# A change to a kernel

A Trainium2 kernel in raw Bass. Each change is traced through the code before it is run; then its result is given, and at the end why.

## The inputs

From the reference program:

~~~python
D_MODEL = 1024
BATCH = 1
SEQ = 256
DEPTH = 2
CHUNK = 64
N_MIXERS = 2
N_SSM_LAYERS = (DEPTH + N_MIXERS - 1) // N_MIXERS
N_ATTN_LAYERS = DEPTH // N_MIXERS
SSM_GROUP = 16
SSM_GROUPS = D_MODEL // SSM_GROUP
SSM_STATE = 64
DT_MIN = 1e-3
DT_MAX = 1e-1
DIFF_HEAD_DIM = 64
DIFF_HEADS = D_MODEL // (2 * DIFF_HEAD_DIM)
V_HEAD_DIM = 2 * DIFF_HEAD_DIM
ROPE_THETA = 10000.0
Q_BLOCK = 128
N_EXPERT_GROUPS = 4
EXPERTS_PER_GROUP = 8
TOP_K = 2
D_EXPERT = D_MODEL // 4
EPS = 1e-6
kernel_name = "hybrid_s5_diffattn_hiermoe_stream"
_drawn_inputs = setup_inputs
def setup_inputs(seed: int = 0) -> dict:
    key = jax.random.key(seed)
    ks = jax.random.split(key, 32)
    f32 = jnp.float32
    def nrm(k, shape, scale):
        return jax.random.normal(k, shape, f32) * scale
    NA, NB, L = N_SSM_LAYERS, N_ATTN_LAYERS, DEPTH
    G, P, HG = SSM_GROUPS, SSM_STATE, SSM_GROUP
    NG, NE, F = N_EXPERT_GROUPS, EXPERTS_PER_GROUP, D_EXPERT
    D = D_MODEL
    n_idx = jnp.arange(P, dtype=f32)
    return {
        'x': nrm(ks[0], (BATCH, SEQ, D), 1.0),
        'norm_mix_g': 1.0 + nrm(ks[1], (L, D), 0.02),
        'norm_ffn_g': 1.0 + nrm(ks[2], (L, D), 0.02),
        'final_norm_g': 1.0 + nrm(ks[3], (D,), 0.02),
        'ssm_w_in': nrm(ks[4], (NA, D, D), D ** -0.5),
        'ssm_lam_re': -0.5 + nrm(ks[5], (NA, G, P), 0.01),
        'ssm_lam_im': math.pi * n_idx + nrm(ks[6], (NA, G, P), 0.01),
        'ssm_log_dt': jax.random.uniform(ks[7], (NA, G), f32, math.log(DT_MIN), math.log(DT_MAX)),
        'ssm_b_re': nrm(ks[8], (NA, G, P, HG), (0.5 / HG) ** 0.5),
        'ssm_b_im': nrm(ks[9], (NA, G, P, HG), (0.5 / HG) ** 0.5),
        'ssm_c_re': nrm(ks[10], (NA, G, HG, P), (0.5 / P) ** 0.5),
        'ssm_c_im': nrm(ks[11], (NA, G, HG, P), (0.5 / P) ** 0.5),
        'ssm_d': nrm(ks[12], (NA, D), 1.0),
        'ssm_w_glu': nrm(ks[13], (NA, D, 2 * D), D ** -0.5),
        'attn_w_qkv': nrm(ks[14], (NB, D, 3 * D), D ** -0.5),
        'attn_lambda_q1': nrm(ks[15], (NB, DIFF_HEAD_DIM), 0.1),
        'attn_lambda_k1': nrm(ks[16], (NB, DIFF_HEAD_DIM), 0.1),
        'attn_lambda_q2': nrm(ks[17], (NB, DIFF_HEAD_DIM), 0.1),
        'attn_lambda_k2': nrm(ks[18], (NB, DIFF_HEAD_DIM), 0.1),
        'attn_subln_g': 1.0 + nrm(ks[19], (NB, V_HEAD_DIM), 0.02),
        'attn_w_o': nrm(ks[20], (NB, D, D), D ** -0.5),
        'moe_w_router_group': nrm(ks[21], (L, D, NG), D ** -0.5),
        'moe_b_router_group': nrm(ks[22], (L, NG), 0.01),
        'moe_w_router_expert': nrm(ks[23], (L, D, NG, NE), D ** -0.5),
        'moe_b_router_expert': nrm(ks[24], (L, NG, NE), 0.01),
        'moe_w_gate': nrm(ks[25], (L, NG, NE, D, F), D ** -0.5),
        'moe_w_up': nrm(ks[26], (L, NG, NE, D, F), D ** -0.5),
        'moe_w_down': nrm(ks[27], (L, NG, NE, F, D), F ** -0.5),
    }
def setup_inputs(seed=0):
    import zlib
    import numpy as np
    out = dict(_drawn_inputs(seed))
    spreads = {}
    factors = {'final_norm_g': 3.013, 'ssm_lam_re': 8.0, 'attn_subln_g': 3.108}
    for name, (base, spread) in spreads.items():
        noise = np.random.default_rng([zlib.crc32(name.encode()), seed]).standard_normal(out[name].shape)
        drawn = base * np.exp(spread * noise) if base else spread * noise
        out[name] = __import__('jax').numpy.asarray(drawn.astype(out[name].dtype))
    for name, factor in factors.items():
        out[name] = (out[name] * factor).astype(out[name].dtype)
    return out
~~~

## The kernel

This version passes the check below. Parts that the changes do not touch are left out, as marked.

~~~python
import math
from contextlib import ExitStack
import numpy as np
import concourse.bass as bass
from concourse import mybir
F32 = mybir.dt.float32
I32 = mybir.dt.int32
BF16 = mybir.dt.bfloat16
ALU = mybir.AluOpType
ACT = mybir.ActivationFunctionType
AX = mybir.AxisListType
P = 128
D = 1024
T = 256
TT = T // P
KD = D // P
EPS = 1e-6
SB = 4
M = T // SB
PAIRS = 32
PC = 32
OCT = 8
SEG = 8
# ... lines 24 to 29 left out
NQ = E // QE
SLOTS = 32
# ... lines 32 to 36 left out
LATE = 8
SPLIT = 9
# ... lines 39 to 42 left out
C_ID = 0
# ... lines 44 to 46 left out
C_SLOT = C_MINUS + P // 2
C_SKIP = C_SLOT + T + SLOTS
# ... lines 49 to 53 left out
C_N = C_HALF + 2
def slot_plan():
    dense = range(6 * NQ, 6 * NQ + 16)
    order, used, plan = [(s, None) for s in TURNS] + [(SPLIT, None), (SPLIT1, None)], list(DENSE), []
    for i in range(2 * 6 * NQ + 8):
        at = next(n for n, (s, _) in enumerate(order) if not (s == LATE and i in dense) and not (s == SPLIT and i >= 6 * NQ) and not (s == SPLIT1 and i <= 6 * NQ + 16))
        if i == 6 * NQ + 16:
            at = next(n for n, (s, _) in enumerate(order) if s == LATE)
        if i == 6 * NQ + 17:
            at = next(n for n, (s, _) in enumerate(order) if s == SPLIT1)
# ... lines 64 to 82 left out
    for tt in range(TT):
# ... lines 84 to 89 left out
def spread(ap, axis, n):
    a = ap.unsqueeze(axis)
    shape = list(a.shape)
    shape[axis] = n
    return a.to_broadcast(shape)
def build(nc, a, out):
    with ExitStack() as ctx:
# ... lines 97 to 99 left out
        def sem(name):
            return ctx.enter_context(nc.semaphore(name))
        ring = sb("ring", [P, UNITS, UNIT])
        x = sb("x", [P, TT, D])
        xr = sb("xr", [P, TT, KD, P])
        hT = sb("hT", [P, KD, T])
        gains = sb("gains", [P, 2, D])
        con = sb("con", [P, C_N])
# ... lines 108 to 113 left out
        ps = ctx.enter_context(nc.psum_tensor("ps", [P, 8, 512], F32))
        ident = con[:, C_ID:C_ID + P]
        before = con[:, C_BEFORE:C_ONES].bitcast(BF16)
        ones = con[:, C_ONES:C_MINUS].bitcast(BF16)
        minus = con[:, C_MINUS:C_SLOT].bitcast(BF16)
        def part(off, n):
            return work[:, off:off + n]
        Fw = part(0, 4096).rearrange("p (r c) -> p r c", r=PAIRS)
        W2 = part(4096, 8192).rearrange("p (i r c) -> p i r c", i=2, r=PAIRS)
        X = part(12288, 64 * M).rearrange("p (i l r h) -> p i l r h", i=2, l=SEG, r=PAIRS)
        o = 12288 + 64 * M
        Pw = part(o, 3 * 5 * PAIRS).rearrange("p (i j r) -> p i j r", i=3, j=5)
        o += 480
        sc2 = part(o, 64).rearrange("p (i r) -> p i r", i=2)
        o += 64
        dcol = part(o, 8)
        o += 8
        act_y = part(o, 1024).rearrange("p (b s n) -> p b s n", b=2, s=SB)
        bb0 = part(o, 1024)
        o += 1024
        skip = part(o, 256).rearrange("p (q c) -> p q c", q=KD)
        o += 256
        drep = part(o, 128)
        o += 128
        assert o <= 18400
        U4 = gains[:].rearrange("p a n -> p (a n)").rearrange("p (r m) -> p r m", r=PAIRS)
        gT = part(0, 2048).rearrange("p (c t) -> p c t", c=KD)
        bb1 = xr[:, 1, :, :].rearrange("p k q -> p (k q)")
# ... lines 142 to 144 left out
        W1 = [v[:, 0:2048].rearrange("p (i r j c) -> p i r j c", i=2, r=OCT, j=SB) for v in (first_of, second_of)]
        W1T = [v[:, 2048:4096].rearrange("p (i r c) -> p i r c", i=2, r=OCT) for v in (first_of, second_of)]
        Bn = pre[:, 4096:5120].rearrange("p (i r c) -> p i r c", i=2, r=PAIRS)
        mu = pre[:, 11264:12032].rearrange("p (i n r) -> p i n r", i=3, n=SEG)
# ... lines 149 to 152 left out
        Xs = [pre[:, 6144 + 1024 * n:7168 + 1024 * n].rearrange("p (i r m) -> p i r m", i=2, r=OCT) for n in range(PAIRS // OCT)]
        t1 = pre[:, 10240:10752]
        lam = pre[0:32, 11264:12288].rearrange("p (n c) -> p n c", c=P)
        lam2 = work[0:32, 12352:13376].rearrange("p (n c) -> p n c", c=P)
# ... lines 157 to 163 stand in the diff
        sig = part(2048, 1024).rearrange("p (n c) -> p n c", n=2)
        GLU_AT = ((0, 3), (1, 2))
        GLU_OUT = (4, 6, 0, 2)
        GLU_ORDER = (0, 2, 1, 3)
        TURN_AT = {1: (4, 6), 2: (6, 4), 3: (0, 6)}
# ... lines 169 to 221 left out
        at = part(9216, 512)
# ... lines 223 to 233 left out
        s_d = sem("d_in")
        s_con, s_x, s_lam, s_bc, s_router, s_gain0, s_gains, s_gain, s_att = (
            sem(n) for n in ("con_in", "x_in", "lam_in", "bc_in", "router_in", "gain0_in", "gains_in", "gain_in", "att_in"))
        landed = [sem(f"landed{u}") for u in range(SLOTN)]
        out_done = sem("out_done")
        dstep, pstep = sem("dve_steps"), sem("pool_steps")
        squares, var_ready, root_ready, normed = (sem(n) for n in ("squares", "var_ready", "root_ready", "normed"))
        hT_psum, hT_ready, hT_late = sem("hT_psum"), sem("hT_ready"), sem("hT_late")
        g_psum, g_kept = sem("g_psum"), sem("g_kept")
        h_back, p0_ready, p1_ready, r1_done, r2_done = (sem(n) for n in ("h_back", "p0_ready", "p1_ready", "r1_done", "r2_done"))
        mixed = sem("mixed")
        dt_ready, er_ready, arg_ready, sin_ready = (sem(n) for n in ("dt_ready", "er_ready", "arg_ready", "sin_ready"))
        lam_ready, lam_psum, c_psum, c_ready = (sem(n) for n in ("lam_ready", "lam_psum", "c_psum", "c_ready"))
        cleared, half_clear, rest_clear, warm = sem("cleared"), sem("half_clear"), sem("rest_clear"), sem("warm")
        u_done, u4_ready, u4_late = sem("u_done"), sem("u4_ready"), sem("u4_late")
        w1_ready, w1_first, w2_ready, w1_turned, w1T_ready = (
            sem(n) for n in ("w1_ready", "w1_first", "w2_ready", "w1_turned", "w1T_ready"))
        part_ready = sem("part_ready")
# ... lines 252 to 257 stand in the diff
        logits_done, gate_sub, gate_exp, mask_ready, pos_done, cum_ready = (
            sem(n) for n in ("logits_done", "gate_sub", "gate_exp", "mask_ready", "pos_done", "cum_ready"))
        sel_ready, scw_ready, gathered, xg_low, xg_high = (
            sem(n) for n in ("sel_ready", "scw_ready", "gathered", "xg_low", "xg_high"))
        gate_done, gu_done, sil_ready, hid_ready, turned = (
            sem(n) for n in ("gate_done", "gu_done", "sil_ready", "hid_ready", "turned"))
        down_done, y0_ready, y1_ready, scat0, scat1 = (
            sem(n) for n in ("down_done", "y0_ready", "y1_ready", "scat0", "scat1"))
        back_ready, x_new, x_free = sem("back_ready"), sem("x_new"), sem("x_free")
        w_kept, hi_ready, rest_ready, mid_ready, split_ready = (
            sem(n) for n in ("w_kept", "hi_ready", "rest_ready", "mid_ready", "split_ready"))
        x_late, rope_ready = sem("x_late"), sem("rope_ready")
        qkv_done, qkv_kept, v_kept, qk_turned, qkT_ready = (
            sem(n) for n in ("qkv_done", "qkv_kept", "v_kept", "qk_turned", "qkT_ready"))
        lam_sum, lam_exp = sem("lam_sum"), sem("lam_exp")
        scores_done, peak_ready, exp_ready, att_ready, att_turned, attT_ready, av_done = (
            sem(n) for n in ("scores_done", "peak_ready", "exp_ready", "att_ready", "att_turned", "attT_ready", "av_done"))
        osq, ovar, oroot, o_ready, o_turned, oT_ready, wo_done = (
            sem(n) for n in ("osq", "ovar", "oroot", "o_ready", "o_turned", "oT_ready", "wo_done"))
        final_ready = sem("final_ready")
# ... lines 278 to 293 left out
        MOST = 2 * MAXPASS * NQ
# ... lines 295 to 298 left out
            return eng.value_load(cum[l][0:1, NQ + q + 1:NQ + q + 2], min_val=1, max_val=MOST)
        def passes_since(eng, q):
            return eng.value_load(cum[1][0:1, 17 + q:18 + q], min_val=0, max_val=MAXPASS * NQ)
        def qkv_bank(tt, c):
# ... lines 303 to 312 stand in the diff
            pr = slice(OCT * o + 4 * b, OCT * o + 4 * b + 4)
            for i in range(2):
                copy(X[:, i, 0, pr, 1:SEG], src[:, i, SEG - 1, :, 0:SEG - 1])
                ins = copy(X[:, i, 1:SEG, pr, :], src[:, i, 0:SEG - 1, :, :])
# ... lines 317 to 319 left out
        def _(sp):
            for tt in range(TT):
                sp.dma_start(x[:, tt, :], a["x"][0, tt * P:(tt + 1) * P, :]).then_inc(s_x, 16)
            sp.dma_start(con[:], a["con"]).then_inc(s_con, 16)
# ... lines 324 to 328 left out
            for i, n in enumerate(("re", "im")):
# ... lines 330 to 351 left out
            sp.wait_ge(u_done, 4)
            glu(0, 0)
            sp.wait_ge(u_done, 8)
# ... lines 355 to 365 left out
            sp.wait_ge(w2_ready, 4)
# ... lines 367 to 380 left out
            def freed(i):
# ... lines 382 to 395 left out
                at = last if last < 6 * NQ else last - 6 * NQ - 8
# ... lines 397 to 423 left out
            for tt in range(TT):
                sp.wait_ge(final_ready, tt + 1)
                sp.dma_start(out[0, tt * P:(tt + 1) * P, :], xr[:, tt, :, :].rearrange("p k q -> p (k q)")).then_inc(out_done, 16)
            sp.wait_ge(out_done, 32)
        @block.gpsimd
        def _(pool):
            def pool_link(ins, n):
                ins.then_inc(pstep, 1)
                pool.wait_ge(pstep, n)
            def clear(v, pieces):
                n = v.shape[1] // pieces
                for k in range(pieces):
                    ins = pool.memset(v[:, n * k:n * k + n], 0.0)
                ins.then_inc(cleared, 1)
            clear(pre[:, 8192:10240], 2)
# ... lines 439 to 468 stand in the diff
                act.dma_start(dst, src).then_inc(s, 16)
            dma(lam[:, 0, :], a["ssm_lam_re"][0].rearrange("(r g) p -> r (g p)", g=2), s_lam)
            dma(lam[:, 1, :], a["ssm_lam_im"][0].rearrange("(r g) p -> r (g p)", g=2), s_lam)
# ... lines 472 to 474 left out
            def square(tt, src):
                act.activation(xr[:, tt, :, :].rearrange("p k q -> p (k q)"), src, ACT.Square,
                               accum_out=small[:, 8 + tt:9 + tt]).then_inc(squares, 1)
            def keep_turned(i, banks):
                for b in range(2):
                    if i == 0:
                        act.wait_ge(hT_psum, b + 1)
                    for k in (2 * b, 2 * b + 1):
                        ins = act.activation(hT[:, k, :], ps[:, banks + b, 256 * (k % 2):256 * (k % 2) + 256], ACT.Copy,
# ... lines 484 to 491 left out
            def norm_raw(first):
                act.wait_ge(scat1, first)
                for tt in range(TT):
                    act.copy(x[:, tt, 512:1024], ps[:, 2 * tt + 1, :]).then_inc(x_late, 1)
# ... lines 496 to 531 left out
            act.copy(gq[:, 0, :], ps[:, 7, 0:KD]).then_inc(g_kept, 1)
# ... lines 533 to 541 left out
            for i in range(2):
                act.copy(Cc[:, i, :, :].rearrange("p r c -> p (r c)"), ps[:, 4 + i, :]).then_inc(c_ready, 1)
            act.wait_ge(cleared, 1)
# ... lines 545 to 549 left out
            def stack_by(b, ns):
                act.wait_ge(u_done, 2 * b + 2)
                for n in ns:
                    stack(act.copy, b, n).then_inc(u4_ready, 1)
            def first(o):
                if o >= 2:
                    act.wait_ge(w1_turned, 2 * o - 2)
                if o == 0:
                    act.wait_ge(bbar_ready, 1)
                for i in range(2):
                    act.copy(W1[o % 2][:, i, :, 0, :].rearrange("p r (g c) -> p r g c", g=2),
                             spread(Bb[:, i, OCT * o:OCT * o + OCT, :], 2, 2)).then_inc(w1_first, 1)
            def keep_w1T(o, i):
# ... lines 563 to 566 left out
                for g in range(2):
                    act.activation(W1T[o % 2][:, i, :, 64 * g:64 * g + 64], src[:, :, g, :], ACT.Copy,
                                   scale=con[:, C_HALF + g:C_HALF + g + 1]).then_inc(w1T_ready, 1)
            def keep_x(o, bs):
                for b in bs:
                    act.wait_ge(v_done, 2 * o + b + 1)
# ... lines 573 to 615 stand in the diff
                if o >= 2:
                    act.wait_ge(g_turned, o - 1)
                act.activation(act_y[:, o % 2, :, :].rearrange("p s (r c) -> p r s c", r=4),
                               ps[:, o, :].rearrange("p (r s c) -> p r s c", r=4, s=SB), ACT.Gelu_apprx_tanh).then_inc(gelu_ready, 1)
            def keep_g(o):
                act.wait_ge(g_turned, o + 1)
                for c in range(2):
# ... lines 623 to 629 stand in the diff
            keep_g(1)
            own(1)
            gelu(2)
            keep_g(2)
# ... lines 634 to 652 left out
            def moe(l):
                act.activation(small[:, 40:41], small[:, 41:42], ACT.Exp)
                banks = [(tt, b) for tt in range(TT) for b in range(2)]
# ... lines 656 to 680 left out
                for q in range(NQ):
# ... lines 682 to 684 left out
                    with act.Fori(0, passes) as p:
# ... lines 686 to 691 left out
                        if l == 0:
                            act.wait_ge(scat1, n + 1)
                            act.copy(turned_both, ps[:, 7, :]).then_inc(back_ready, 1)
                        else:
                            act.copy(hidT, ps[:, 7, 0:256]).then_inc(back_ready, 1)
                        act.wait_ge(gathered, 2 * n + 2 * l + 4)
                        keep_gathered()
                        if l == 0:
                            act.wait_ge(down_done, 2 * n + 3)
                            act.copy(yy[:, 512:1024], ps[:, 7, :]).then_inc(y1_ready, 1)
                        else:
                            m = m0 + p
                            act.wait_ge(y0_ready, n + 1)
                            act.copy(y_hi[:, 0:512], yy[:, 0:512]).then_inc(hi_ready, 1)
# ... lines 706 to 709 left out
                            act.copy(y_hi[:, 512:1024], yy[:, 512:1024]).then_inc(hi_ready, 1)
                            for half in range(2):
                                act.wait_ge(rest_ready, 2 * m + half + 1)
                                act.copy(y_mid[:, 512 * half:512 * half + 512], yy[:, 512 * half:512 * half + 512]).then_inc(mid_ready, 1)
# ... lines 714 to 744 left out
            def keep_att(g):
# ... lines 746 to 748 left out
                act.copy(atT[:, g % 2, :], ps[:, groups[g][4], :]).then_inc(attT_ready, 1)
            def keep_o(g):
                act.wait_ge(av_done, g + 1)
                if g < 2:
                    dst = osb[0][:, 512 * g:512 * g + 512]
                else:
                    dst = osb[1][:, 256 * (g - 2):256 * (g - 2) + 256]
                act.copy(dst, ps[:, groups[g][5], 0:512 if g < 2 else 256]).then_inc(osq, 1)
# ... lines 757 to 760 left out
            def keep_oT(n):
                act.wait_ge(o_turned, n + 1)
                if n < 2:
                    dst, src = oT[:, 4 * n:4 * n + 4, 0:P], ps[:, 5 - n, :]
                else:
                    dst, src = oT[:, 2 * n - 4:2 * n - 2, P:2 * P], ps[:, 4, 0:2 * P]
                act.copy(dst, src.rearrange("p (h t) -> p h t", t=P)).then_inc(oT_ready, 1)
# ... lines 768 to 813 left out
        def _(dve):
            count = [0]
            def link(ins):
                count[0] += 1
                ins.then_inc(dstep, 1)
                dve.wait_ge(dstep, count[0])
# ... lines 820 to 828 left out
            def scale_tile(tt):
                TS(scales[:, tt, :], ident, small[:, 14 + tt:15 + tt], None, ALU.mult).then_inc(normed, 1)
# ... lines 831 to 850 left out
            dve.sem_inc(hid_ready, 1)
            for k in range(4):
                ins = dve.memset(part(4096 + 1024 * k, 1024), 0.0)
            ins.then_inc(half_clear, 1)
# ... lines 855 to 881 left out
            dve.sem_inc(arg_ready, 1)
# ... lines 883 to 897 left out
            link(TTo(V(5), V(5), V(6), ALU.subtract))
            link(TTo(V(3), V(4), V(0), ALU.mult))
            link(TTo(V(4), V(5), V(0), ALU.mult))
            dve.sem_inc(lam_ready, 1)
# ... lines 902 to 908 left out
            link(dve.tensor_copy(dcol, ps[:, 3, 192:200]))
            def cmul(dst, n, v, w):
                s = [t1[:, 128 * k:128 * k + 32 * n].rearrange("p (n r) -> p n r", n=n) for k in range(4)]
                TTo(s[0], v(0), w(0), ALU.mult)
                TTo(s[1], v(1), w(1), ALU.mult)
                TTo(s[2], v(0), w(1), ALU.mult)
# ... lines 915 to 920 stand in the diff
            powers(Pw, 2, 1, 1, 1)
            powers(Pw, 3, 2, 2, 1)
            link(TS(Pw[:, 2, 1:5, :], Pw[:, 1, 1:5, :], -1.0, None, ALU.mult))
            dve.sem_inc(pow_ready, 1)
# ... lines 925 to 927 left out
            for i in range(2):
                TTo(r16(t1), Bn[:, i, :, :], spread(lam_ps[:, 2, :], 2, 16), ALU.mult)
                link(TTo(r16(second_ps), Bn[:, 1 - i, :, :], spread(lam_ps[:, 3, :], 2, 16), ALU.mult))
                link(TTo(Bb[:, i, :, :], r16(t1), r16(second_ps), ALU.add if i else ALU.subtract))
            dve.sem_inc(bbar_ready, 1)
            v3 = lambda v: v[:, 0:OCT * 48].rearrange("p (r j c) -> p r j c", r=OCT, j=3)
            def weights(o):
                pr = slice(OCT * o, OCT * o + OCT)
                pw = lambda i: spread(powers_ps[:, i, 1:4, pr].rearrange("p j r -> p r j"), 3, 16)
                bb = lambda i: spread(Bb[:, i, pr, :], 2, 3)
                if o >= 2:
                    dve.wait_ge(w1_turned, 2 * o - 2)
                for i in range(2):
                    TTo(v3(t1), pw(0), bb(i), ALU.mult)
                    link(TTo(v3(second_ps), pw(1), bb(1 - i), ALU.mult))
                    link(TTo(W1[o % 2][:, i, :, 1:4, :].rearrange("p r j (g c) -> p r j g c", g=2), spread(v3(t1), 3, 2),
                             spread(v3(second_ps), 3, 2), ALU.add if i else ALU.subtract))
                    dve.sem_inc(w1_ready, 1)
# ... lines 946 to 962 stand in the diff
            def advance(dst, src, P_, Q_, by):
                TTo(P_, src, by(0), ALU.mult)
                TTo(Q_[:, 0], src[:, 1], by(2)[:, 0], ALU.mult)
                link(TTo(Q_[:, 1], src[:, 0], by(1)[:, 0], ALU.mult))
                link(TTo(dst, dst, P_, ALU.add))
                link(TTo(dst, dst, Q_, ALU.add))
            def skips(half):
                dve.wait_ge(k_done, 2 * half + 2)
                taps = ps[:, 6 + half, :].rearrange("p (q n) -> p q n", q=KD // 2)[:, :, 0:PC]
                TTo(taps, taps, skip[:, 4 * half:4 * half + 4, :], ALU.add).then_inc(k_ready, 1)
            def local_states(half):
                rs = slice(16 * half, 16 * half + 16)
                tmp = [v[:, 0:256].rearrange("p (i r h) -> p i r h", i=2, r=16) for v in (scanP, scanQ)]
                dve.wait_ge(v_kept_late, 6 if half else 2)
                for l in range(1, SEG):
                    n = SEG if l < SEG - 1 else SEG - 1
                    dst = X[:, :, l + 1, rs, :] if l < SEG - 1 else X[:, :, 0, rs, 1:SEG]
                    by = lambda i: spread(spread(mu[:, i, 0, rs], 1, 2), 3, n)
                    advance(dst, X[:, :, l, rs, 0:n], tmp[0][:, :, :, 0:n], tmp[1][:, :, :, 0:n], by)
            def carries(half):
                rs = slice(16 * half, 16 * half + 16)
                at = lambda h: X[:, :, 0, rs, h]
                tmp = [v[:, 0:32].rearrange("p (i r) -> p i r", i=2) for v in (scanP, scanQ)]
                for h in range(1, SEG - 1):
                    advance(at(h + 1), at(h), tmp[0], tmp[1], lambda i: spread(mu[:, i, SEG - 1, rs], 1, 2))
            def carried(o):
                pr = slice(OCT * o, OCT * o + OCT)
                flat = hT[:].rearrange("p k t -> p (k t)")
                n = 2 * OCT * SEG * (SEG - 1)
                tmp = [flat[:, n * k:n * k + n].rearrange("p (i l r h) -> p i l r h", i=2, l=SEG - 1, r=OCT) for k in range(2)]
                by = lambda i: spread(mu[:, i, 0:SEG - 1, pr], 3, SEG)
                start = lambda i: spread(X[:, i, 0, pr, :], 1, SEG - 1)
                for i in range(2):
                    TTo(tmp[0][:, i], start(i), by(0), ALU.mult)
# ... lines 997 to 1004 stand in the diff
                    dve.tensor_copy(Xs[o][:, i, :, 0:SEG], X[:, i, 0, pr, :])
                link(TTo(dst, dst, tmp[0].rearrange("p i l r h -> p i l (r h)"), ALU.add))
                for i in range(2):
                    ins = TTo(Xs[o][:, i, :, SEG:64].rearrange("p r (l h) -> p l r h", h=SEG), X[:, i, 1:SEG, pr, :], tmp[1][:, i], ALU.add)
                link(ins)
                dve.sem_inc(state, 1)
# ... lines 1011 to 1023 stand in the diff
                dve.wait_ge(sig_ready, turn_no + 1)
                link(TTo(sig[:, 1, :], ps[:, GLU_OUT[n], :], sig[:, 0, :], ALU.mult))
                TTo(x[:, tt, 512 * c:512 * c + 512], x[:, tt, 512 * c:512 * c + 512], sig[:, 1, :], ALU.add).then_inc(mixed, 1)
# ... lines 1027 to 1035 left out
            def first_best(dst, v, n, best, tmp, least):
                link(RED(best, v, AX.X, ALU.max))
                link(TTo(tmp, v, spread(best, 2, n), ALU.is_equal))
                link(STT(tmp, tmp, -16.0, spread(con[:, C_SLOT:C_SLOT + n], 1, TT), ALU.mult, ALU.add))
                link(RED(least, tmp, AX.X, ALU.min))
                link(TTo(dst, tmp, spread(least, 2, n), ALU.is_equal))
            def moe(l):
# ... lines 1043 to 1045 left out
                base = 0 if l == 0 else dve.value_load(cum[0][0:1, 2 * NQ:2 * NQ + 1], min_val=1, max_val=MOST)
# ... lines 1047 to 1053 left out
                TTo(r(8, 4), gl, spread(c2(0), 2, NG), ALU.subtract).then_inc(gate_sub, 1)
# ... lines 1055 to 1061 left out
                TTo(r(128, 8), r(64, 8), spread(c2(0), 2, NE), ALU.subtract).then_inc(gate_sub, 1)
# ... lines 1063 to 1077 left out
                dve.sem_inc(mask_ready, 1)
                sel4 = lambda v: v.rearrange("p a (e s) -> p a e s", e=QE)
                def select(strip, slots):
                    for tt in range(TT):
                        TTo(sel4(sel)[:, tt], spread(slot1[:, tt, strip], 2, SLOTS),
                            spread(con[:, slots], 1, QE), ALU.is_equal).then_inc(sel_ready, 1)
# ... lines 1084 to 1098 left out
                if l == 1:
                    dve.wait_ge(scw_ready, 2 * base + 2)
# ... lines 1101 to 1116 left out
                dve.sem_inc(cum_ready, 1)
                dve.wait_ge(gathered, 2 * (base + l) + 1)
# ... lines 1119 to 1144 left out
                dve.wait_ge(gathered, 2 * (base + l) + 2)
                dve.wait_ge(scw_ready, 2 * (base + l) + 2)
                select(strip1, slots1)
                for q in range(NQ):
# ... lines 1149 to 1152 left out
                    with dve.Fori(0, passes) as p:
# ... lines 1154 to 1172 left out
                        else:
# ... lines 1174 to 1178 left out
                            for half in range(2):
# ... lines 1180 to 1182 left out
                                TTo(here, here, y_hi[:, 512 * half:512 * half + 512], ALU.subtract).then_inc(rest_ready, 1)
                            for half in range(2):
                                here = yy[:, 512 * half:512 * half + 512]
                                dve.wait_ge(mid_ready, 2 * m + half + 1)
                                TTo(low_half(half), here, y_mid[:, 512 * half:512 * half + 512], ALU.subtract).then_inc(split_ready, 1)
# ... lines 1188 to 1190 left out
                if l == 0:
# ... lines 1192 to 1196 left out
                    for tt in range(TT):
# ... lines 1198 to 1202 left out
                        dve.sem_inc(rope_ready, 1)
# ... lines 1204 to 1328 left out
        def _(pe):
            mm = pe.matmul
            def turn():
                pe.wait_ge(normed, 2)
                for b in range(4):
                    for k in (2 * b, 2 * b + 1):
                        for tt in range(TT):
                            ins = mm(ps[:, b, 256 * (k % 2) + P * tt:256 * (k % 2) + P * tt + P], x[:, tt, P * k:P * k + P],
                                     scales[:, tt, :], start=True, stop=True)
                    ins.then_inc(hT_psum, 1)
            def turn_tile(i, tt):
# ... lines 1340 to 1353 stand in the diff
                pe.wait_ge(normed, 2 * l + 3 + tt)
                mm(ps[:, BACK[tt][b], :].rearrange("p (k q) -> p q k", k=KD), scales[:, tt, :],
                   x[:, tt, 512 * b:512 * b + 512].rearrange("p (q k) -> p q k", k=KD),
                   start=True, stop=False, skip_group_check=True).then_inc(h_back, 1)
            def logits(l, tt):
# ... lines 1359 to 1362 left out
                for k in range(KD):
                    ins = mm(ps[:, 5, 36 * tt:36 * tt + 36], hT[:, k, tt * P:(tt + 1) * P], wr[:, l, k, :],
# ... lines 1365 to 1367 left out
            for first in (turned, down_done, scat0, scat1):
                pe.sem_inc(first, 1)
            pe.wait_ge(s_con, 16)
            pe.wait_ge(s_gain0, 16)
            pe.transpose(ps[:, 7, 0:KD], grow[0:KD, :], ident[0:KD, 0:KD]).then_inc(g_psum, 1)
            turn()
# ... lines 1374 to 1381 stand in the diff
                    ins = mm(ps[:, c // 2, 256 * (c % 2):256 * (c % 2) + 256], win[c // 4][:, k, P * (c % 4):P * (c % 4) + P],
                             hT[:, k, :], start=(k == 0), stop=(k == KD - 1))
                if ks[-1] == KD - 1:
                    ins.then_inc(u_done, 1)
            def turn_params():
                pe.wait_ge(lam_ready, 1)
                pe.wait_ge(s_d, 16)
                for n in range(4):
                    pe.transpose(lam_ps[:, n, :], lam2[:, n + 1, :], ident[0:32, 0:32]).then_inc(lam_psum, 1)
                pe.transpose(ps[:, 3, 192:200], drep[0:8, :], ident[0:8, 0:8]).then_inc(lam_psum, 1)
                pe.wait_ge(s_bc, 64)
                idg = ident.rearrange("p (r g h) -> p r g h", g=2, h=16)
                for i in range(2):
                    for q in range(KD):
                        for g in range(2):
                            ins = mm(ps[64 * g:64 * g + 64, 4 + i, 64 * q:64 * q + 64], Cn[:, i, q, :], idg[:, :, g, :],
                                     start=True, stop=True)
                ins.then_inc(c_psum, 1)
            def turn_w1(o, i):
# ... lines 1401 to 1407 left out
                for r in range(OCT):
                    ins = pe.transpose(ps[:, 4 + r // 4, P * (r % 4):P * (r % 4) + P],
                                       W1[o % 2][:, i, r, :, :].rearrange("p j c -> p (j c)"), ident)
# ... lines 1411 to 1424 stand in the diff
                    if r % 4 == 3:
                        ins.then_inc(v_done, 1)
            def taps(o):
                pe.wait_ge(w2_ready, o + 1)
                if o == 0:
                    pe.wait_ge(block_b, 4)
                    pe.wait_ge(w1_ready, 8)
                for quad in range(2):
                    for lo, hi, tap in ((0, PC, Cb), (PC, P, W2)):
                        for i in range(2):
                            for r in range(4):
                                pair = OCT * o + 4 * quad + r
                                at0 = P * (pair // 4 % 4)
                                ins = mm(ps[32 * r:32 * r + 32, 6 + pair // 16, at0 + lo:at0 + hi], BB[i][:, pair, :], tap[:, i, pair, 0:hi - lo],
                                         start=(i == 0), stop=(i == 1))
                ins.then_inc(k_done, 1)
            inputs(0)
            turn_params()
            inputs(1)
            inputs(2)
# ... lines 1445 to 1469 stand in the diff
                    return ps[64 * h:64 * h + 64, o, P * (r % 4):P * (r % 4) + P]
                across = [4 * (n % 2) + n // 2 for n in range(OCT)]
                pe.wait_ge(f_ready, 16 if o < 2 else 32)
                for r in across:
                    mm(rows(r), U4[:, OCT * o + r, :], Fw[:, OCT * o + r, :], start=(r % 4 == 0), stop=False, skip_group_check=True)
                pe.wait_ge(state, o + 1)
                pe.wait_ge(v_kept_late, 4 if o < 2 else 6)
                for i in range(2):
                    for r in across:
                        ins = mm(rows(r), Xs[o][:, i, r, :], W2[:, i, OCT * o + r, :], start=False, stop=(i == 1),
                                 skip_group_check=True)
                ins.then_inc(y_done, 1)
            def turn_g(o):
                pe.wait_ge(gelu_ready, o + 1)
                for i in range(SB):
                    ins = pe.transpose(ps[:, o, P * i:P * i + P], act_y[:, o % 2, i, :], ident)
                ins.then_inc(g_turned, 1)
            def glu(n, ks):
                tt, c = n % 2, n // 2
                for k in ks:
                    if k % 2 == 0:
                        pe.wait_ge(g_ready, k // 2 + 1)
                    for half in range(2):
# ... lines 1493 to 1495 left out
                        ins = mm(ps[:, GLU_OUT[n] + half, :], gT[:, k, tt * P:(tt + 1) * P], win[u][:, k, :],
                                 start=(k == 0), stop=(k == KD - 1))
                if k == KD - 1:
                    ins.then_inc(glu_done, 1)
            y(0)
# ... lines 1501 to 1506 stand in the diff
            glu(1, range(4))
            y(2)
            y(3)
# ... lines 1510 to 1514 left out
            def residual(l, tt, half):
                pe.wait_ge(mixed, 4 * l + 2 + 2 * tt)
                return mm(ps[:, 2 * tt + half, :], ident, x[:, tt, 512 * half:512 * half + 512], start=True, stop=True)
            def moe(l):
                banks = [(tt, b) for tt in range(TT) for b in range(2)]
                for tt, b in banks[1:]:
                    normed_rows(l, tt, b)
                def less(i, ready, done, n):
                    tt, b = banks[n]
# ... lines 1524 to 1541 left out
                mm(ps[:, 5, 192:224], ones, msk[:, 1, :], start=False, stop=True).then_inc(pos_done, 1)
# ... lines 1543 to 1801 left out
~~~

## The check

Each version is built for the chip and then run in the instruction-level simulator with its race detector on. The run must end, and the outputs must be finite and agree with the reference within bounds. A version can fail by a data race, a semaphore race, a deadlock, NaN or inf, wrong values, a read of memory that it has not written, or a refusal by the build. The simulator fills memory that was never written with NaN and refuses most reads of bytes that still belong to an earlier tile.

## Change 1, to the kernel above

~~~diff
--- before.py
+++ after.py
@@ -157,7 +157,9 @@
         scanP, scanQ = pre[:, 10240:10752], pre[:, 10752:11264]
         t3 = xr[:, 0, 0:4, :].rearrange("p k q -> p (k q)")
         t4 = xr[:, 0, 4:8, :].rearrange("p k q -> p (k q)")
-        V_AT = (0, 0, 0, 2)
+        V_AT = (2, 0, 0, 2)
+        dense = part(0, 4096).rearrange("p (n r s c) -> p n r s c", n=8, r=OCT, s=SB)
+        mu_ps = ps[:, 6, 320:384].rearrange("p (i r) -> p i r", i=2)
         powers_ps = ps[:, 6, 0:480].rearrange("p (i j r) -> p i j r", i=3, j=5)
         second_ps = ps[:, 7, :]
         lam_ps = ps[:, 3, 0:128].rearrange("p (n r) -> p n r", n=4)
@@ -252,6 +254,7 @@
         k_done, k_ready, f_ready, v_done = (sem(n) for n in ("k_done", "k_ready", "f_ready", "v_done"))
         v_kept_x, v_kept_late = sem("v_kept_x"), sem("v_kept_late")
         bbar_ready, block_b, pow_ready = sem("bbar_ready"), sem("block_b"), sem("pow_ready")
+        d_ready = sem("d_ready")
         state = sem("state")
         y_done, gelu_ready, g_turned, g_ready = (sem(n) for n in ("y_done", "gelu_ready", "g_turned", "g_ready"))
         glu_done, sig_ready, glu_prod = sem("glu_done"), sem("sig_ready"), sem("glu_prod")
@@ -303,10 +306,10 @@
             return c if tt == 0 else 6 if c == 5 else c % 2
         def first_item(eng, l):
             return 0 if l == 0 else eng.value_load(cum[0][0:1, 2 * NQ:2 * NQ + 1], min_val=1, max_val=MOST) + 1
-        def stack(copy, b, n):
+        def stack(copy, b, n, banks=1):
             quad, j = n // 4, n % 4
-            ups = ps[:, b, :].rearrange("p (c h l s) -> p c l h s", c=2, l=SEG, s=SB)
-            dst = U4[32 * j:32 * j + 32, :, :].rearrange("p (c a) (l h) -> p c a l h", a=4, l=SEG)[:, 2 * b:2 * b + 2, quad, :, :]
+            ups = ps[:, b:b + banks, :].rearrange("p b (c h l s) -> p (b c) l h s", c=2, l=SEG, s=SB)
+            dst = U4[32 * j:32 * j + 32, :, :].rearrange("p (c a) (l h) -> p c a l h", a=4, l=SEG)[:, 2 * b:2 * b + 2 * banks, quad, :, :]
             return copy(dst, ups[32 * quad:32 * quad + 32, :, :, :, SB - 1 - j])
         def inputs_kept(copy, o, b):
             src = ps[:, V_AT[o] + b, :].rearrange("p (r i l h) -> p i l r h", r=4, i=2, l=SEG)
@@ -439,30 +442,23 @@
             clear(bb0, 1)
             pool.wait_ge(hT_psum, 1)
             clear(bb1, 1)
-            pool.wait_ge(cleared, 3)
-            pool.wait_ge(half_clear, 1)
             pool.wait_ge(rest_clear, 1)
             pool.wait_ge(pow_ready, 1)
             pool.wait_ge(c_ready, 2)
             v4 = lambda v: v.rearrange("p (r j c) -> p r j c", r=OCT, j=SB)
-            n = 0
             for o in range(PAIRS // OCT):
                 pr = slice(OCT * o, OCT * o + OCT)
                 pw = lambda i: spread(Pw[:, i, 1:5, pr].rearrange("p j r -> p r j"), 3, 16)
                 cc = lambda i: spread(Cc[:, i, pr, :], 2, SB)
                 for i in range(2):
+                    n = 2 * o + i
                     pool.tensor_tensor(v4(t3), pw(0 if i == 0 else 2), cc(0), ALU.mult).then_inc(pstep, 1)
-                    pool_link(pool.tensor_tensor(v4(t4), pw(1 if i == 0 else 0), cc(1), ALU.mult), n + 2)
-                    for g in range(2):
-                        h = slice(64 * g, 64 * g + 64)
-                        dst = W2[h, i, pr, :].rearrange("p r (s c) -> p r s c", s=SB)[:, :, :, 16 * g:16 * g + 16]
-                        ins = pool.tensor_tensor(dst, v4(t3)[h], v4(t4)[h], ALU.subtract)
-                        if g == 0:
-                            ins.then_inc(pstep, 1)
-                    pool_link(ins, n + 4)
-                    n += 4
-                pool.sem_inc(w2_ready, 1)
-            clear(part(0, 4096), 4)
+                    pool_link(pool.tensor_tensor(v4(t4), pw(1 if i == 0 else 0), cc(1), ALU.mult), 2 * n + 2)
+                    pool.tensor_tensor(dense[:, n], v4(t3), v4(t4), ALU.subtract).then_inc(d_ready, 1)
+                    pool.wait_ge(d_ready, n + 1)
+            for half in range(2):
+                pool.wait_ge(w2_ready, 2 * half + 2)
+                clear(part(2048 * half, 2048), 2)
         @block.scalar
         def _(act):
             def dma(dst, src, s):
@@ -573,43 +569,58 @@
                     inputs_kept(act.copy, o, b).then_inc(v_kept_late, 1)
             def own(half):
                 act.wait_ge(k_ready, half + 1)
-                if half == 0:
-                    act.wait_ge(cleared, 4)
+                act.wait_ge(cleared, 4 + half)
                 for j in range(SB):
                     for r in range(4):
                         kps = ps[32 * r:32 * r + 32, 6 + half, :].rearrange("p (q n) -> p q n", q=KD // 2)
                         dst = Fw[32 * j:32 * j + 32, 16 * half:16 * half + 16, :].rearrange("p (q a) n -> p q a n", a=4)
                         act.copy(dst[:, :, r, 32 * (3 - j):P], kps[:, :, 0:32 * (j + 1)]).then_inc(f_ready, 1)
-            act.wait_ge(normed, 2)
+            def spread_w2(n):
+                o, i = n // 2, n % 2
+                if n == 0:
+                    act.wait_ge(half_clear, 1)
+                act.wait_ge(d_ready, n + 1)
+                for g in range(2):
+                    h = slice(64 * g, 64 * g + 64)
+                    dst = W2[h, i, OCT * o:OCT * o + OCT, :].rearrange("p r (s c) -> p r s c", s=SB)[:, :, :, 16 * g:16 * g + 16]
+                    ins = act.copy(dst, dense[h, n])
+                if i:
+                    ins.then_inc(w2_ready, 1)
             stack_by(0, range(6))
             first(0)
             first(1)
             stack_by(0, range(6, 16))
             keep_w1T(0, 0)
-            stack_by(1, range(8, 12))
             keep_w1T(0, 1)
-            stack_by(1, range(12, 16))
+            stack_by(1, range(4, 8))
             keep_w1T(1, 0)
+            stack_by(1, range(8, 16))
             first(2)
+            keep_x(0, (0,))
             keep_w1T(1, 1)
+            spread_w2(0)
             first(3)
-            keep_x(0, (0,))
             keep_x(1, (0,))
+            for n in range(1, 4):
+                spread_w2(n)
             act.wait_ge(cleared, 3)
             for i in range(2):
                 for g in range(2):
                     h = slice(64 * g, 64 * g + 64)
                     act.copy(BB[i][h, :, 16 * g:16 * g + 16], Bb[h, i, :, :]).then_inc(block_b, 1)
-            stack_by(2, range(4))
             keep_w1T(2, 0)
-            stack_by(2, range(4, 16))
             keep_w1T(2, 1)
-            stack_by(3, range(4))
+            act.wait_ge(u_done, 8)
+            for n in range(16):
+                stack(act.copy, 2, n, 2).then_inc(u4_ready, 1)
             keep_w1T(3, 0)
-            stack_by(3, range(4, 16))
+            spread_w2(4)
+            spread_w2(5)
             keep_w1T(3, 1)
+            own(0)
             keep_x(2, (0, 1))
-            own(0)
+            spread_w2(6)
+            spread_w2(7)
             keep_x(3, (0, 1))
             def gelu(o):
                 act.wait_ge(y_done, o + 1)
@@ -623,7 +634,6 @@
                     ins = act.copy(gT[:, 2 * o + c, :].rearrange("p (h l s) -> p s l h", h=SEG, s=SB),
                                    ps[:, o, :].rearrange("p (s c l h) -> p c s l h", s=SB, c=2, l=SEG)[:, c])
                 ins.then_inc(g_ready, 1)
-            act.wait_ge(w2_ready, 4)
             gelu(0)
             gelu(1)
             keep_g(0)
@@ -915,6 +925,18 @@
                 link(TTo(s[3], v(1), w(0), ALU.mult))
                 TTo(dst(0), s[0], s[1], ALU.subtract)
                 link(TTo(dst(1), s[2], s[3], ALU.add))
+            def step_powers(lo, n, by, base):
+                link(dve.tensor_copy(mu_ps, mu[:, 0:2, by, :]))
+                v = lambda i: mu[:, i, base:base + n, :]
+                w = lambda i: spread(mu_ps[:, i, :], 1, n)
+                s = [at[:, 128 * k:128 * k + 32 * n].rearrange("p (n r) -> p n r", n=n)
+                     for k, at in enumerate((t1, second_ps, t1, second_ps))]
+                TTo(s[0], v(0), w(0), ALU.mult)
+                TTo(s[1], v(1), w(1), ALU.mult)
+                TTo(s[2], v(0), w(1), ALU.mult)
+                link(TTo(s[3], v(1), w(0), ALU.mult))
+                TTo(mu[:, 0, lo:lo + n, :], s[0], s[1], ALU.subtract)
+                link(TTo(mu[:, 1, lo:lo + n, :], s[2], s[3], ALU.add))
             def powers(table, lo, n, by, base):
                 cmul(lambda i: table[:, i, lo:lo + n, :], n,
                      lambda i: table[:, i, base:base + n, :], lambda i: spread(table[:, i, by, :], 1, n))
@@ -946,17 +968,15 @@
             weights(0)
             weights(1)
             dve.wait_ge(u_done, 4)
-            for n in range(8):
+            for n in range(4):
                 stack(dve.tensor_copy, 1, n).then_inc(u4_late, 1)
-            weights(2)
             link(dve.tensor_copy(mu[:, 0:2, 0, :], Pw[:, 0:2, 4, :]))
-            powers(mu, 1, 1, 0, 0)
-            powers(mu, 2, 2, 1, 0)
-            powers(mu, 4, 4, 3, 0)
+            step_powers(1, 1, 0, 0)
+            step_powers(2, 2, 1, 0)
+            step_powers(4, 4, 3, 0)
             link(TS(mu[:, 2, :, :], mu[:, 1, :, :], -1.0, None, ALU.mult))
-            weights(3)
-            TTo(skip, spread(con[:, C_SKIP:C_SKIP + PC], 1, KD), spread(dcol, 2, PC), ALU.mult)
             for o in range(2):
+                weights(o + 2)
                 dve.wait_ge(v_done, 2 * o + 2)
                 link(inputs_kept(dve.tensor_copy, o, 1))
                 dve.sem_inc(v_kept_x, 1)
@@ -997,8 +1017,8 @@
                     ins = TTo(tmp[1][:, i], start(1 - i), by(1 if i else 2), ALU.mult)
                 link(ins)
                 dst = X[:, :, 1:SEG, pr, :].rearrange("p i l r h -> p i l (r h)")
-                if o == 0:
-                    dve.wait_ge(w2_ready, 4)
+                if o == 1:
+                    dve.wait_ge(d_ready, 8)
                 if o == 2:
                     dve.wait_ge(k_done, 4)
                 for i in range(2):
@@ -1011,13 +1031,15 @@
             for half in range(2):
                 local_states(half)
                 if half == 0:
+                    link(TTo(skip, spread(con[:, C_SKIP:C_SKIP + PC], 1, KD), spread(dcol, 2, PC), ALU.mult))
+                else:
+                    skips(1)
+                carries(half)
+                if half == 0:
                     skips(0)
                     dve.wait_ge(u_done, 8)
-                carries(half)
                 carried(2 * half)
                 carried(2 * half + 1)
-                if half == 0:
-                    skips(1)
             def gated(turn_no):
                 n = GLU_ORDER[turn_no]
                 tt, c = n % 2, n // 2
@@ -1340,14 +1362,12 @@
                 for k in range(KD):
                     if k % 4 == 0:
                         pe.wait_ge(x_late if k else x_new, tt + 1)
-                    ins = mm(ps[:, TURN_AT[i][tt] + k // 4, P * (k % 4):P * (k % 4) + P], x[:, tt, P * k:P * k + P], ident,
-                             start=True, stop=True)
+                    ins = pe.transpose(ps[:, TURN_AT[i][tt] + k // 4, P * (k % 4):P * (k % 4) + P], x[:, tt, P * k:P * k + P], ident)
                 ins.then_inc(hT_psum, 1)
             def turn_raw(i, tt, g):
                 pe.wait_ge(mixed, 4 * (i // 2) + 2 * tt + g + 1)
                 for k in range(4 * g, 4 * g + 4):
-                    ins = mm(ps[:, TURN_AT[i][tt] + g, P * (k % 4):P * (k % 4) + P], x[:, tt, P * k:P * k + P], ident,
-                             start=True, stop=True)
+                    ins = pe.transpose(ps[:, TURN_AT[i][tt] + g, P * (k % 4):P * (k % 4) + P], x[:, tt, P * k:P * k + P], ident)
                 if g:
                     ins.then_inc(hT_psum, 1)
             def normed_rows(l, tt, b):
@@ -1374,8 +1394,10 @@
             def inputs(c, ks=range(KD)):
                 if c % 4 == 0 and ks[0] == 0:
                     pe.wait_ge(landed[c // 4], 16)
+                if c == 4 and ks[0] == 0:
+                    pe.wait_ge(v_kept_late, 1)
                 if c == 6:
-                    pe.wait_ge(bbar_ready, 1)
+                    pe.wait_ge(v_kept_x, 1)
                 for k in ks:
                     if c == 0 and k % 2 == 0:
                         pe.wait_ge(hT_ready if k < 4 else hT_late, k // 2 % 2 + 1)
@@ -1411,14 +1433,15 @@
                 ins.then_inc(w1_turned, 1)
             def drive(o):
                 pe.wait_ge(w1T_ready, 4 * o + 4)
+                pe.wait_ge(u4_ready, (16, 28, 44, 44)[o])
+                if o == 0:
+                    pe.wait_ge(bbar_ready, 1)
+                if o == 1:
+                    pe.wait_ge(u4_late, 4)
+                if o == 2:
+                    pe.wait_ge(v_kept_late, 2)
+                    pe.wait_ge(v_kept_x, 2)
                 for r in range(OCT):
-                    if r % 4 == 0:
-                        b = r // 4
-                        pe.wait_ge(u4_ready, (16 if b == 0 else 24, 24, 40, 56)[o])
-                        if o == 1 or (o == 0 and b == 1):
-                            pe.wait_ge(u4_late, 8)
-                        if o in (1, 2):
-                            pe.wait_ge(v_kept_x if b else v_kept_late, o)
                     for i in range(2):
                         ins = mm(ps[:, V_AT[o] + r // 4, P * (r % 4) + 64 * i:P * (r % 4) + 64 * i + 64], W1T[o % 2][:, i, r, :],
                                  U4[:, OCT * o + r, :], start=True, stop=True)
@@ -1445,25 +1468,22 @@
             turn_w1(0, 0)
             inputs(3)
             turn_w1(0, 1)
-            inputs(4, range(4))
             turn_w1(1, 0)
-            inputs(4, range(4, KD))
+            drive(0)
             turn_w1(1, 1)
-            drive(0)
+            inputs(4)
             drive(1)
             inputs(5)
             turn_w1(2, 0)
             inputs(6)
             turn_w1(2, 1)
+            inputs(7)
             taps(0)
             taps(1)
-            inputs(7)
             turn_w1(3, 0)
             drive(2)
             turn_w1(3, 1)
             drive(3)
-            taps(2)
-            taps(3)
             def y(o):
                 def rows(r):
                     h = r // 4
@@ -1501,6 +1521,8 @@
             y(1)
             turn_g(0)
             turn_g(1)
+            taps(2)
+            taps(3)
             glu(0, range(4))
             glu(2, range(4))
             pe.wait_ge(f_ready, 32)
~~~

### Trace

1. Hunks in order.
   - Constants: `V_AT` becomes (2,0,0,2); new `dense` on `part(0, 4096)`; new `mu_ps` in PSUM bank 6, columns 320:384. New semaphore `d_ready`. `stack` gains `banks`.
   - Pool: waits on `cleared` 3 and `half_clear` go; it writes `dense[:, n]` and clears Fw in two halves after `w2_ready` 2 and 4.
   - ACT: `own` waits `cleared` 4+half; new `spread_w2`; reordered stacks, `keep_x` and `own(0)`; waits on `normed` 2 and `w2_ready` 4 go.
   - DVE: `step_powers`; four stacks instead of eight; `weights(2)` and `weights(3)` move into the loop; `carried` waits `d_ready` 8 at o==1; `skips` move.
   - PE: transposes replace identity matmuls; new waits in `inputs` and `drive`; reordered drives; `taps(2)` and `taps(3)` move behind `turn_g(1)`.

2. PSUM banks 2 and 3. `drive(0)` now writes them. `lam_ps` and dcol's source are in bank 3, and `if o == 0: pe.wait_ge(bbar_ready, 1)` follows their DVE reads. Can `inputs(4)` and `inputs(6)` overwrite kept data? `inputs(4)` (bank 2) waits `v_kept_late` 1, raised by `keep_x(0, (0,))`. `inputs(6)` (bank 3) waits `v_kept_x` 1, raised by the DVE copy for o=0. Closed.

3. Counts in `drive`. ACT stacks bank 0 sixteen times, then bank 1 for n 4..15: 28. DVE adds `u4_late` 4. The double stack adds 16, giving 44. Thresholds (16, 28, 44, 44) match. `drive(1)` overwrites banks 0 and 1 after 28 and `u4_late` 4. `drive(2)` reuses them after `v_kept_late` 2 and `v_kept_x` 2. `y(0)` waits `v_kept_late` 4, which covers both copies of `drive(2)`; `y(2)` waits 6. All hold.

4. Double stack view: (b c) merges with strides 512 and 256, so four chunks of 256; the destination slice `2 * b:2 * b + 2 * banks` is 4:8. Shapes match, partition starts are multiples of 32, and `act.wait_ge(u_done, 8)` precedes it. Nothing amiss.

5. `mu_ps` against `powers_ps`. Columns 320:384 belong to its i=2 plane; `weights` reads only `pw(0)` and `pw(1)`, columns 0:320. `step_powers(4, 4, 3, 0)` uses 128 columns per scratch. Each multiply has one PSUM input (`w`), and the subtract reads `t1` in SBUF with `second_ps` in PSUM. The Trainium skill's PSUM page allows a VectorE instruction at most one PSUM tensor input, so these are legal. PE enters bank 6 in `taps(0)` only after `w1_ready` 8, past `weights(3)`.

6. Pool and W2. Each `dense[:, n]` is 8·4·16 = 512 columns, so n 0..3 fill 0:2048 and n 4..7 fill 2048:4096. ACT raises `w2_ready` after n = 1, 3, 5, 7. Pool clears the first half at 2 and the second at 4, giving `cleared` 4 and 5; `own(0)` and `own(1)` wait for exactly those. The removed `half_clear` wait reappears in `spread_w2(0)`; `rest_clear` reaches ACT through `d_ready`.

7. Is there a cycle? ACT `spread_w2(1..3)` needs only Pool's `d_ready`, and Pool waits for nothing from `w2_ready` until all eight products are written. PE `turn_w1(2, 1)` needs ACT's `keep_w1T(2, 0)`, which follows the BB copies. `weights(3)` needs `w1_turned` 4, given by `turn_w1(1, 1)` before `drive(1)`. `own(0)` needs `k_ready` 1, from `skips(0)` after `k_done` 2, from `taps(1)` with `w2_ready` 2. `skips(1)` needs `k_done` 4, behind `y(0)`, `y(1)`, `turn_g`; those need `state` 2 and `gelu_ready` 2, both reached before `skips(1)`. No cycle in the printed lines.

8. `carried` and `Xs`. `Xs[1]` waits `d_ready` 8; `Xs[0]` now has only the transitive `d_ready` 4 through `skips(0)`. Whether Cc lies under `Xs[0]` is decided in lines 149 to 152, left out. `Xs[2]` still waits `k_done` 4. Its scratch in hT follows `u_done` 8.

9. The moved taps. Which buffers must survive until `taps(2)` and `taps(3)`? They read `BB[i][:, pair, :]` for pairs 16..31, plus Cb and W2. Two buffers are cleared for the block form: `bb0 = part(o, 1024)` and `bb1`, and ACT waits `cleared` 3, after both, before filling `BB[0]` and `BB[1]`. The statement binding BB is not printed, but 32 pairs × 32 columns = 1024 matches each. So pair p of `BB[0]` is at bb0 columns 32p: 16..31 occupy 512:1024.

10. Just before bb0 stands `act_y = part(o, 1024)` with o not advanced: the same bytes. `act_y[:, b]` is 4·128 = 512 columns. `gelu(0)` writes 0:512, pairs 0..15, already consumed by `taps(0)` and `taps(1)`. `gelu(1)` writes `act_y[:, 1]`, bb0 512:1024, exactly pairs 16..31. Its wait is `y_done` 2, with `g_turned` only for o >= 2. No `k_done` 4 stands in its way.

11. Does some line put `taps(2)` ahead of `gelu(1)`? Formerly both late taps preceded `y(0)` on PE, so `y_done` covered them. Now PE runs `y(1)`, `turn_g(0)`, `turn_g(1)`, `taps(2)`, `taps(3)`, and `turn_g(1)` waits `gelu_ready` 2. The overwrite is therefore complete before `taps(2)` on every schedule. Nothing refills BB afterwards.

12. What kind of failure? The BB fill and `gelu(1)`, both on ACT, are ordered through PE's wait for `block_b` 4 in `taps(0)` and then `y_done` 2, and the tap reads follow through `gelu_ready`. The accesses are ordered, the bytes were written and are finite fp32. The i=0 tap matmuls for pairs 16..31 multiply GELU outputs in place of block-diagonal B. Those taps enter `skips(1)`, `own(1)`, Fw rows 16..31, then `y(2)` and `y(3)`: half the SSM channels get a wrong short convolution, which flows through GLU, attention and MoE.

13. The PE transposes of 128×128 fp32 x tiles with `ident` have matching shapes and PSUM destinations. In `own(1)`, `cleared` 5 comes from Pool after `w2_ready` 4, which ACT raises before it, in `spread_w2(7)`. No issue there.

14. Weighing: the overwrite of bb0 by `gelu(1)` is certain and ordered, so no race report precedes it. The `Xs[0]` question rests on an unseen line. The forecast is a run that ends with finite but wrong output.

Verdict before the run: it gives wrong values (chance of passing: 4 in 100).

### Result

The version failed with a data race.

~~~text
PsumBankConflict: PSUM bank conflict (core 0): PE WRITE(ps) and the earlier Activation READ(ps) both use PSUM bank 0, partitions 0-31, and nothing orders them: the earlier instruction is Activation instruction #140 and engine PE is only synchronized with Activation instructions through #136.
Prior Instruction I-751 : ACT TensorCopy out=[dt.float32@work_set+14720:[[18560, 128], [256, 7], [1, 32]]] in=[dt.float32@ps_set+64:[[4096, 128], [8, 7], [128, 4], [1, 8]]]  update:S[v_kept_late]++1
Current Instruction I-6305 :  PE Matmult wait:S[f_ready]>=16 out=[dt.float32@ps_set:[[4096, 64], [1, 128]]] in=[dt.float32@work_set:[[18560, 128], [1, 128]], dt.float32@gains_set:[[2048, 128], [1, 64]]] start_tensor_calc=True stop_tensor_calc=False tile_size=(128, 64) tile_position=(0, 0) 
~~~

## Trying a fix

PE's write to bank 0 with the `f_ready` 16 wait is the first Fw matmul of `y(0)`. ACT #140 writes work at 14720 = 12288 + 2048 + 256 + 128: X with i=1, l=1, pair 16, the last copy of `keep_x(2, ...)` for b=0. The change moved `own(0)` ahead of it, so `f_ready` 16 no longer implies that read; PE knows ACT only through #136. Step 3 relied on `v_kept_late` 4, but `y` waits for it after the Fw matmuls. That wait must precede the first write; there it also covers bank 1 and, with 6, `y(2)` and `y(3)`. Separately, as steps 9 to 11 found, `gelu(1)` likely overwrites BB pairs 16..31 before the moved taps. Placing the taps before `y(1)` lets `y_done` 2 protect them.

~~~diff
--- before.py
+++ after.py
@@ -1491,8 +1491,8 @@
                 across = [4 * (n % 2) + n // 2 for n in range(OCT)]
                 pe.wait_ge(f_ready, 16 if o < 2 else 32)
+                pe.wait_ge(v_kept_late, 4 if o < 2 else 6)
                 for r in across:
                     mm(rows(r), U4[:, OCT * o + r, :], Fw[:, OCT * o + r, :], start=(r % 4 == 0), stop=False, skip_group_check=True)
                 pe.wait_ge(state, o + 1)
-                pe.wait_ge(v_kept_late, 4 if o < 2 else 6)
                 for i in range(2):
                     for r in across:
@@ -1519,9 +1519,9 @@
                     ins.then_inc(glu_done, 1)
             y(0)
+            taps(2)
+            taps(3)
             y(1)
             turn_g(0)
             turn_g(1)
-            taps(2)
-            taps(3)
             glu(0, range(4))
             glu(2, range(4))
~~~

`keep_x(2, (0, 1))` needs only `v_done` 6, so the earlier wait for 4 cannot close a cycle, and bank 0 is free before the first matmul. `taps(2)` and `taps(3)` need `w2_ready` 3 and 4, reached without `y(1)`; they write bank 7, and `gelu(0)` touches only pairs 0..15. The remaining risk is a race that the early stop hid, such as Cc under `Xs[0]`, which rests on left-out lines. Passing is more likely than not. Chance of passing: 81 in 100.

The patched version passed the check.

The check found no conflict or wrong value in the patched version, which was not run on a chip. The first hunk, which moves the `v_kept_late` wait above the `Fw` matmuls, cures the reported fault. The second hunk, which moves the taps, was not tested alone, and its BB layout is a guess at left-out lines; it gives up the change's placement behind `turn_g(1)`. "needs only `v_done` 6" is false: ACT first passes `own(0)`. Restoring `keep_x(2, (0, 1))` before `own(0)` would also mend bank 0.

## Why change 1 failed

The Trainium skill's PSUM page requires two engines on one bank and quadrant to be kept apart, different bytes included, and the check enforces it. Before the change `keep_x(2, (0, 1))` preceded `own(0)` on ACT, so the `Fw` matmuls were safe through ACT's program order. A chip would be exposed to harm: that page reports `PSUM_COLLISION` with wrong reads, and the matmul may also overwrite bytes not yet copied.

The trace in hindsight. Step 3 went wrong: "`y(0)` waits `v_kept_late` 4, which covers both copies of `drive(2)`". The number is right, the place was not checked: the wait stood below the `for r in across:` loop with its `start=(r % 4 == 0)` matmuls.

Step 14's claim that no race report would come first falls with it.

Steps 10 to 12 named a second hazard, `gelu(1)` overwriting `bb0` before `taps(2)`. The printed lines support the shared bytes, though the pair layout of BB is inferred. No run showed the wrong values: the conflict stopped the first run. In the patched version `taps(2)` and `taps(3)` precede `y(1)` on PE, so `y_done` 2 holds `gelu(1)` back until they have read BB.

To carry over. When a producer's copies are reordered on one engine, recheck every consumer whose semaphore wait covered the earlier copies only through that order. Compare each wait's position with the consumer's first write to the bank, not only its count.
